# A change to a kernel

A Trainium2 kernel in raw Bass. Each change is traced through the code before it is run; then its result is given, and at the end why.

## The inputs

From the reference program:

~~~python
D_MODEL = 1024
BATCH = 1
SEQ = 512
DEPTH = 1
DEC_BATCH = 8
DEC_SEQ = 8
PAST_LEN = 4096
PAGE_SIZE = 128
HG_HEADS = 8
HG_DK = D_MODEL // HG_HEADS
HG_DV = HG_DK
HG_WIDTH = HG_HEADS * HG_DK
HG_CHUNK = 32
NSA_HEADS = 16
NSA_HD = D_MODEL // NSA_HEADS
NSA_KV_HEADS = 4
NSA_GROUP = NSA_HEADS // NSA_KV_HEADS
NSA_WIDTH = NSA_HEADS * NSA_HD
KV_WIDTH = NSA_KV_HEADS * NSA_HD
N_NSA_BRANCH = 3
CMP_BLOCK = 32
SEL_BLOCK = 64
SEL_TOPK = 8
WINDOW = 512
Q_BLOCK = 128
SEL_Q_BLOCK = 64
FORCE_BONUS = 1.0e4
ATT_SCALE = NSA_HD ** -0.5
N_BRANCH = 2
D_FF = 2816
CONV_W = 3
EPS = 1e-6
NEG = -1e30
IN_SPLITS = (HG_WIDTH,) * 4 + (NSA_WIDTH,) + (KV_WIDTH,) * 6 + (NSA_HEADS * N_NSA_BRANCH, N_BRANCH * D_MODEL)
IN_COLS = sum(IN_SPLITS)
IN_OFFSETS = [int(o) for o in np.cumsum(IN_SPLITS)[:-1]]
kernel_name = 'hybrid_hgrn2_nsa_convffn_step'
_drawn_inputs = setup_inputs
def setup_inputs(seed: int = 0) -> dict:
    key = jax.random.key(seed)
    ks = jax.random.split(key, 24)
    f32 = jnp.float32
    n_pages = PAST_LEN // PAGE_SIZE
    n_used = DEC_BATCH * n_pages
    n_pool = (5 * n_used + 3) // 4
    wb = min(WINDOW, PAST_LEN)
    nrm = lambda k, shape, s: jax.random.normal(k, shape, f32) * s
    page_table = jax.random.permutation(ks[0], n_pool)[:n_used].reshape(DEC_BATCH, n_pages).astype(jnp.int32)
    return {
        'x_prompt': nrm(ks[1], (BATCH, SEQ, D_MODEL), 1.0),
        'x_sample': nrm(ks[2], (DEC_BATCH, DEC_SEQ, D_MODEL), 1.0),
        'cache_cmp_kv': nrm(ks[3], (DEPTH, n_pool, PAGE_SIZE, 2, NSA_KV_HEADS, NSA_HD), 1.0),
        'cache_sel_kv': nrm(ks[4], (DEPTH, n_pool, PAGE_SIZE, 2, NSA_KV_HEADS, NSA_HD), 1.0),
        'page_table': page_table,
        'state_win_kv': nrm(ks[5], (DEPTH, DEC_BATCH, wb, 2, NSA_KV_HEADS, NSA_HD), 1.0),
        'state_hgrn': nrm(ks[6], (DEPTH, DEC_BATCH, HG_HEADS, HG_DK, HG_DV), 0.5),
        'state_conv': nrm(ks[7], (DEPTH, DEC_BATCH, CONV_W - 1, 2 * D_FF), 1.0),
        'w_in': nrm(ks[8], (DEPTH, D_MODEL, IN_COLS), D_MODEL ** -0.5),
        'hg_lb_logits': nrm(ks[9], (DEPTH + 1, HG_WIDTH), 0.1),
        'hg_norm_g': 1.0 + nrm(ks[10], (DEPTH, HG_DV), 0.05),
        'w_out': nrm(ks[11], (DEPTH, D_MODEL, D_MODEL), D_MODEL ** -0.5),
        'w_up': nrm(ks[12], (DEPTH, D_MODEL, 2 * D_FF), D_MODEL ** -0.5),
        'conv_w': nrm(ks[13], (DEPTH, CONV_W, 2 * D_FF), 0.5),
        'conv_b': nrm(ks[14], (DEPTH, 2 * D_FF), 0.01),
        'w_down': nrm(ks[15], (DEPTH, D_FF, D_MODEL), D_FF ** -0.5),
        'g_pre_mix': 1.0 + nrm(ks[16], (DEPTH, D_MODEL), 0.05),
        'g_post_mix': 1.0 + nrm(ks[17], (DEPTH, D_MODEL), 0.05),
        'g_pre_ffn': 1.0 + nrm(ks[18], (DEPTH, D_MODEL), 0.05),
        'g_post_ffn': 1.0 + nrm(ks[19], (DEPTH, D_MODEL), 0.05),
    }
def setup_inputs(seed=0):
    import zlib
    import numpy as np
    out = dict(_drawn_inputs(seed))
    spreads = {}
    factors = {'conv_b': 6.082}
    for name, (base, spread) in spreads.items():
        noise = np.random.default_rng([zlib.crc32(name.encode()), seed]).standard_normal(out[name].shape)
        drawn = base * np.exp(spread * noise) if base else spread * noise
        out[name] = __import__('jax').numpy.asarray(drawn.astype(out[name].dtype))
    for name, factor in factors.items():
        out[name] = (out[name] * factor).astype(out[name].dtype)
    return out
~~~

## The kernel

This version passes the check below. Parts that the changes do not touch are left out, as marked.

~~~python
import numpy as np
import concourse.bass as bass
from concourse import mybir
from contextlib import ExitStack
F32 = mybir.dt.float32
BF16 = mybir.dt.bfloat16
U32 = mybir.dt.uint32
I32 = mybir.dt.int32
ALU = mybir.AluOpType
ACT = mybir.ActivationFunctionType
AX = mybir.AxisListType
P = 128
D = 1024
T = 512
SB = 8
ST = 8
S = SB * ST
N = T + S
NHF = N // 2
KD = D // P
PT = T // P
TT = PT + 1
# ... lines 23 to 32 left out
NPG = 32
# ... lines 34 to 57 left out
B_NG = B_NQ + 4
B_MG = B_NG + 1
# ... lines 60 to 63 left out
PGC = 4
NPC = NPG // PGC
NC = NPC + 2
LAG = NC + 6
K_POOL = (0, 1, 2)
KAHEAD, VAHEAD = 4, 3
NKR, NVR = 6, 5
def wait(eng, semaphore, value):
    if value > 0:
        eng.wait_ge(semaphore, value)
def build(nc, x_p, x_s, cache_c, cache_s, ptab, win_kv, st_hg, st_cv, w_in, lb_lg, hg_g, w_out, w_up,
# ... lines 75 to 77 left out
    with ctx:
# ... lines 79 to 90 left out
        scanm = sb("scanm", [P, N])
# ... lines 92 to 130 left out
        def view(n, start=None):
            a = at[0] if start is None else start
            at[0] = a + n
            assert at[0] <= M, (at[0], M)
            return mem[:, a:a + n]
        hT = view(KD * N).rearrange("p (k n) -> p k n", n=N)
        a_ohg = at[0]
        ohg = view(KD * N).rearrange("p (k n) -> p k n", n=N)
        wring = view(NSLOT * KD * WB)
        wslot = [wring[:, s * KD * WB:(s + 1) * KD * WB] for s in range(NSLOT)]
# ... lines 141 to 149 left out
        qb, gb, eb, rb, fb, xb = [[view(N) for _ in range(2)] for _ in range(6)]
        vt = [view(TT * P).rearrange("p (i c) -> p i c", c=P) for _ in range(2)]
        vm = [view(CPT * P).rearrange("p (c v) -> p c v", v=P) for _ in range(PT)]
# ... lines 153 to 157 left out
        dec = [view(NCH + SB) for _ in range(2)]
        st = view((NCH + 1) * P).rearrange("p (c v) -> p c v", v=P)
        s0s = [view(SB * P).rearrange("p (b v) -> p b v", v=P) for _ in range(2)]
        s1s = view(SB * P).rearrange("p (b v) -> p b v", v=P)
        at[0] = a_h
        xt = [view(D) for _ in range(TT)]
        xn = [view(D) for _ in range(2)]
# ... lines 165 to 168 left out
        onsa = view(KD * N).rearrange("p (k n) -> p k n", n=N)
        kT = view(4 * N).rearrange("p (b g n) -> p b g n", b=2, g=2)
# ... lines 171 to 174 left out
        a_d = at[0]
        nqT = view(KD * N).rearrange("p (k n) -> p k n", n=N)
        pr = [[view(T) for _ in range(2)] for _ in range(2)] + [[view(T), scanm[:, 0:T]]]
        pT = [[view(T).rearrange("p (j t) -> p j t", t=P) for _ in range(2)] for _ in range(2)]
# ... lines 179 to 181 left out
        at[0] = a_d
# ... lines 183 to 185 left out
        nr = NSLOT * KD * WB // (PGC * KV)
        ering = [wring[:, s * PGC * KV:(s + 1) * PGC * KV].rearrange("p (g c) -> p g c", c=KV)
                 for s in [(B_MG % NSLOT * (nr // NSLOT) + i) % nr for i in range(nr)]]
        ering += [view(PGC * KV).rearrange("p (g c) -> p g c", c=KV) for _ in range(NKR + NVR - len(ering))]
        kTs = [view(2 * PGC * P).rearrange("p (g n) -> p g n", g=2) for _ in range(2)]
        pTs = [view(PGC * P).rearrange("p (j q) -> p j q", q=P)]
        kring, vring = ering[0:NKR], ering[NKR:]
# ... lines 193 to 198 left out
        psm, psg, pscT = view(P), view(P), [view(P) for _ in range(2)]
        pair, imp, imr, pen32 = view(NSB), view(NSB + 1), view(NSB + 1), view(NSB + 1)
        penq = [view(NSB + 1) for _ in range(2)]
        assert at[0] <= a_d
        a_x1 = a_kvt - SB * 2 * KV
        at[0] = a_x1
        x1 = view(TT * D).rearrange("p (i c) -> p i c", c=D)
        gqm, gqf = view(D), view(D)
        a_f = at[0]
        xr = [view(D) for _ in range(2)]
        hn = [view(D) for _ in range(2)]
        assert at[0] <= a_r
        at[0] = a_r + KD * N
# ... lines 212 to 218 stand in the diff
        EXT = EXS + SB * (ST + 2)
        ext = [[view(EXT) for _ in range(2)] for _ in range(2)]
        CVW = EXT - 2
        cva = [[view(EXT) for _ in range(2)] for _ in range(2)]
        sge = [view(EXT) for _ in range(2)]
        cog = [view(2 * (2 + 2 * SB)) for _ in range(2)]
        NCO = 2 + 2 * SB
        cvx = view(2 * FF)
        cvi, cvo = cvx[0:2 * SB, :], cvx[32:32 + NCO, :]
        tw = [view(KD // 2 * NHF, a_ohg + q * KD // 2 * NHF).rearrange("p (k n) -> p k n", n=NHF) for q in range(4)]
# ... lines 229 to 235 left out
        s4m = weights4(junk2[:, 0:4 * P])
# ... lines 237 to 240 left out
        ps = ctx.enter_context(nc.psum_tensor("ps", [P, 8, 512], F32))
# ... lines 242 to 316 left out
        pg_k = [sem(f"pg_k{i}") for i in range(NKR)]
        pg_g = [sem(f"pg_g{i}") for i in range(NKR)]
        pg_v = [sem(f"pg_v{i}") for i in range(NVR)]
        ek_ok = sem("ek_ok")
# ... lines 321 to 343 left out
        ons_ok = sem("ons_ok")
        mge_ok = sem("mge_ok")
        mp = sem("mp")
        mg_a = sem("mg_a")
        mg_v = sem("mg_v")
        ms_ok = sem("ms_ok")
        mt_ok = sem("mt_ok")
        u_hT = sem("u_hT")
# ... lines 352 to 379 left out
        def wcols(b):
# ... lines 381 to 394 left out
            if b < B_MG:
                return [(s[:, 0:KD * NH * BR].rearrange("p (k c) -> p k c", c=NH * BR),
                         w_in3[:, :, O_NG:O_NG + NH * BR])]
            if b < B_WO:
                o = O_MG + WB * (b - B_MG)
# ... lines 400 to 416 left out
        def pu(u):
            return ps[:, 2 * (u % 2):2 * (u % 2) + 2, 0:NHF]
        def halves(v):
            return v.rearrange("p (a n) -> p a n", a=2)
        def block_used(b):
# ... lines 422 to 427 left out
            if b < B_MG:
                return proj, U_NG + 1
            if b < B_WO:
                return mp, 7 * (b - B_MG) + 7
# ... lines 432 to 440 left out
        def hquads():
            return hT[:, 0:4, 0:NHF], hT[:, 0:4, NHF:N], hT[:, 4:8, 0:NHF], hT[:, 4:8, NHF:N]
        NPR = T - NHF
        def ext_n1(e):
            return e[:, 2 + NHF:2 + T], e[:, EXS:EXT].rearrange("p (b t) -> p b t", t=ST + 2)[:, :, 2:2 + ST]
        def n1_parts(v):
            return v[:, 0:NPR], v[:, NPR:NHF].rearrange("p (b t) -> p b t", t=ST)
# ... lines 448 to 453 left out
        STEPS = [(i, gp, r, br) for i in range(PT) for gp in range(2) for r in range(R) for br in range(2)]
# ... lines 455 to 459 left out
        def lands(ring, pages, window):
            n = []
            for kq in range(SB * (NPC + 1)):
                n.append((n[kq - ring] if kq >= ring else 0) + 16 * (pages if kq % (NPC + 1) < NPC else window))
            return n
        kland, gland = lands(NKR, PGC - len(K_POOL), 1), lands(NKR, len(K_POOL), 0)
        vland = lands(NVR, PGC, 1)
        def v_used(kq):
            bb, cc = divmod(kq - NVR, NPC + 1)
            return NC * bb + cc + 1
# ... lines 470 to 472 left out
        def _(sp):
            def weights(b):
                if b >= NSLOT:
                    sp.wait_ge(*block_used(b - NSLOT))
                for dst, src in wcols(b):
                    sp.dma_start(dst, src).then_inc(w_in_s[b % NSLOT], 16)
# ... lines 479 to 482 left out
            for k, a in enumerate((g_pm, g_pf)):
# ... lines 484 to 488 left out
            weights(0)
            weights(1)
# ... lines 491 to 493 left out
            for b in range(2, B_MG):
                weights(b)
# ... lines 496 to 501 left out
            def e_load(kq, what, pages):
                b, c = divmod(kq, NPC + 1)
                ring, sems = ((kring, pg_k), (vring, pg_v))[what]
                slot, signal = ring[kq % len(ring)], sems[kq % len(ring)]
                if c == NPC:
# ... lines 507 to 522 left out
            for s in range(NC * SB + LAG):
                b, c = divmod(s + KAHEAD, NC)
                if b < SB and c <= NPC:
                    kq = b * (NPC + 1) + c
                    if kq >= KAHEAD:
                        wait(sp, ek_ok, kq - NKR + 1)
                        e_load(kq, 0, K_SP)
                b, c = divmod(s + VAHEAD - LAG, NC)
                if 0 <= b < SB and c <= NPC:
                    kq = b * (NPC + 1) + c
# ... lines 533 to 541 stand in the diff
            sp.wait_ge(ons_ok, 1)
            sp.dma_start(gqm, g_qm.to_broadcast([P, D])).then_inc(par_in, 16)
            sp.dma_start(gqf, g_qf.to_broadcast([P, D])).then_inc(par_in, 16)
            sp.dma_start(cvi, st_cv.rearrange("l b w c -> (l b w) c")).then_inc(cvi_in, 16)
            for b in range(B_MG + NKR // 2 + 1, B_UP):
                weights(b)
            for i in range(TT):
                wait(sp, x1_ok, i - 1)
                sp.dma_start(xr[i % 2][0:TR[i], :], xrows(i)).then_inc(xr_in[i % 2], 16)
            for b in range(B_UP, B_ALL):
                weights(b)
# ... lines 553 to 564 left out
        def _(pool):
# ... lines 566 to 584 left out
            c(g.memset(scanm[:, T:N].rearrange("p (c t) -> p c t", t=ST)[:, :, 0:1], 0.0))
# ... lines 586 to 598 left out
            def gather(n):
                for _ in range(n):
# ... lines 601 to 641 left out
            def e_gather(kq):
                b, c = divmod(kq, NPC + 1)
                for j in K_POOL:
                    i = b * NPG + c * PGC + j
                    pool.indirect_dma_start(kring[kq % NKR][:, j, :], None, pool_rows,
                                            bass.IndirectOffsetOnAxis(sidx[:, i:i + 1], 0)).then_inc(pg_g[kq % NKR], 16)
# ... lines 648 to 650 left out
            for m, (i, gp, r, br) in enumerate(STEPS):
# ... lines 652 to 658 left out
            for s in range(NC * SB + LAG):
                b, c = divmod(s + KAHEAD, NC)
                if b < SB and c < NPC:
                    kq = b * (NPC + 1) + c
                    if kq >= KAHEAD:
                        wait(pool, ek_ok, kq - NKR + 1)
                        e_gather(kq)
            pool.wait_ge(es_ok, NC * SB)
            for q in range(KD):
                b = B_MG + q
# ... lines 669 to 672 left out
                g.tensor_tensor(s1m[q % 2], a21, a22, ALU.add).then_inc(ms_ok, 1)
# ... lines 674 to 679 left out
            def sums_w(j):
# ... lines 681 to 685 left out
                g.tensor_tensor(s1w[j % 2], a21, a22, ALU.add).then_inc(sw_s, 1)
# ... lines 687 to 713 left out
        def _(act):
            a = nc.scalar
            n_a = [0]
            def link(ins):
                ins.then_inc(a_dn, 1)
                n_a[0] += 1
                act.wait_ge(a_dn, n_a[0])
# ... lines 721 to 736 left out
            def h_sig(h, k, buf):
# ... lines 738 to 741 left out
                a.activation(halves(buf[h % 2]), pu(u), ACT.Sigmoid).then_inc(eq_ok, 1)
            def h_ef(h):
# ... lines 744 to 746 left out
                a.activation(halves(eb[h % 2]), pu(u), ACT.Sigmoid, scale=-1.0).then_inc(ef_ok, 1)
# ... lines 748 to 751 left out
            def h_v(h):
# ... lines 753 to 756 left out
                a.activation(vt[h % 2][0:S, PT, :], ps[0:S, b0 + 1, 0:P], ACT.Copy).then_inc(vt_ok, 1)
# ... lines 758 to 763 left out
            def h_ktok(h):
# ... lines 765 to 767 left out
                a.activation(ktok_s[0:S, :], ps[0:S, 6, 0:P], ACT.Copy).then_inc(ktok_ok, 1)
            def h_osq(h):
                act.wait_ge(o_ok, h + 1)
                a.activation(fb[h % 2][:, 0:T], ps[:, 7, :], ACT.Square)
                a.activation(fb[h % 2][:, T:N], ps[:, 6, 192:192 + S], ACT.Square).then_inc(osq_ok, 1)
            def h_rs(h):
# ... lines 774 to 776 left out
                link(a.activation(halves(q), ps[:, 4:6, 0:NHF], ACT.Ln, scale=1.0 / P, bias=epsc[:, :]))
                a.activation(q, q, ACT.Exp, scale=-0.5).then_inc(ors_ok, 1)
            def kv_rows(u):
                p, k = divmod(u - U_KV, 5)
                unit(u)
                if k < 4:
                    c0, i = (2 * p + k // 2) * KV, 2 * (k % 2)
                    ins = a.activation(kvt[:, i:i + 2, c0:c0 + KV], ps[:, 2 * (u % 2):2 * (u % 2) + 2, 0:KV], ACT.Copy)
                else:
                    for e in range(2):
                        c0 = (2 * p + e) * KV
                        ins = a.activation(kvt[0:S, PT, c0:c0 + KV], ps[64 * e:64 * e + S, 2 * (u % 2), 0:KV], ACT.Copy)
# ... lines 789 to 817 left out
            for k, (op, os) in enumerate(((cmp_p, cmp_s), (sel_p, sel_s), (win_p, None))):
# ... lines 819 to 827 left out
            for u in range(U_KT, U_CM):
                br, gp = divmod(u - U_KT, 2)
                unit(u)
                a.activation(kT[:, br, gp, 0:T], ps[:, 2 * (u % 2), :], ACT.Copy)
                a.activation(kT[:, br, gp, T:N], ps[:, 2 * (u % 2) + 1, 0:S], ACT.Copy).then_inc(kT_ok, 1)
            for u in range(U_NQ, U_NG):
                unit(u)
                a.activation(halves(nqT[:, u - U_NQ, :]), pu(u), ACT.Copy, scale=SCALE).then_inc(nq_ok, 1)
            unit(U_NG)
            for i in range(TT):
                ins = a.activation(gate[0:TR[i], i, :], ps[0:TR[i], 2 * (U_NG % 2), i * NH * BR:(i + 1) * NH * BR], ACT.Sigmoid)
# ... lines 839 to 842 left out
            def c_evac(i):
# ... lines 844 to 846 left out
                a.activation(pcT[i % 2], ps[:, 7, :].rearrange("p (g t) -> p g t", t=P), ACT.Copy).then_inc(cpT_ok, 1)
            c_exp(0)
            for n in range(NU + TLAG):
# ... lines 850 to 858 left out
                if m >= 0:
# ... lines 860 to 864 left out
                    a.activation(pT[m % 2][0][:, 0:i + 1, :], ps[:, 4, 0:(i + 1) * P].rearrange("p (j t) -> p j t", t=P),
                                 ACT.Copy).then_inc(pT_ok[0], 1)
                if n % NQ == NQ - 3 and n < NU - 3:
                    c_exp(n // NQ + 1)
            def e_c2(b):
                act.wait_ge(c1_ok, b + 1)
                a.activation(kcs, cbank[:, 0:2 * P].rearrange("p (g n) -> p g n", g=2), ACT.Copy, scale=1.0 / CB).then_inc(c2_ok, 1)
# ... lines 872 to 874 left out
            def e_c7(b):
                act.wait_ge(c7_ok, b + 1)
                if b >= 2:
                    act.wait_ge(epv_ok, NC * (b - 2) + 1)
                a.activation(pscT[b % 2], cbank[:, 384:512], ACT.Copy).then_inc(c10_ok, 1)
            def e_exp(b, ks):
                for k in ks:
                    if k == 0:
                        act.wait_ge(enm_ok, b + 1)
                    for q, (o, n) in enumerate(PIECES[k]):
# ... lines 885 to 895 left out
            for s in range(NC * SB + LAG):
                b, c = divmod(s, NC)
                if b < SB and c <= NPC:
                    kq = b * (NPC + 1) + c
                    act.wait_ge(ek_ok, kq + 1)
                    if kq >= 2:
                        bb, cc = divmod(kq - 2, NPC + 1)
                        act.wait_ge(es_ok, NC * bb + cc + 1)
                    a.activation(kTs[kq % 2], ps[:, 0:2, :], ACT.Copy).then_inc(ekT_ok, 1)
                m = s - LAG
                if m >= 0:
                    bb, cc = divmod(m, NC)
# ... lines 908 to 910 left out
                    if cc < NC - 1:
                        ins = a.activation(pTs[m % 2], src, ACT.Copy)
                    else:
                        ins = a.activation(pTs[m % 2][0:S, 0:2, :], src[0:S, 0:2, :], ACT.Copy)
                    ins.then_inc(epT_ok, 1)
                if b + 1 < SB:
                    if c == 3:
                        e_c2(b + 1)
                    if c == 5:
                        e_c5(b + 1)
                    if c == 7:
                        e_c7(b + 1)
# ... lines 923 to 938 stand in the diff
                w = WSEQ.index(("wo", i)) % 4
                act.wait_ge(wo_ok, i + 1)
                if i < PT:
                    link(a.activation(junk2[0:n].rearrange("p (a c) -> p a c", a=2), ps[0:n, 2 * w:2 * w + 2, :], ACT.Square,
                                      accum_out=st_ss[0:n, 1, i:i + 1]))
                else:
                    a.activation(wtail[0:S, 0:512], ps[0:S, 2 * w, :], ACT.Copy)
                    link(a.activation(wtail[0:S, 512:D], ps[64:64 + S, 2 * w, :], ACT.Copy))
                    link(a.activation(junk2[0:n], wtail[0:n], ACT.Square, accum_out=st_ss[0:n, 1, i:i + 1]))
                factor(n, st_ss[0:n, 1, i:i + 1], st_rs[0:n, 1, i:i + 1])
                act.wait_ge(x1_ok, i + 1)
                link(a.activation(junk2[0:n], x1[0:n, i, :], ACT.Square, accum_out=st_ss[0:n, 2, i:i + 1]))
                factor(n, st_ss[0:n, 2, i:i + 1], st_rs[0:n, 2, i:i + 1])
            act.wait_ge(hT_ok, 2 * TT)
            for x in range(2):
                for y in range(2):
                    a.activation(ext[x][y][:, 0:2], ones[:, 0:2], ACT.Copy, scale=0.0)
            def f_out(j):
                act.wait_ge(cot_ok, j + 1)
                a.activation(cvo.rearrange("p (a c) -> p a c", a=2)[:, :, j * P:(j + 1) * P],
                             ps[0:NCO, 6 + j % 2, 0:2 * P].rearrange("p (a c) -> p a c", a=2), ACT.Copy).then_inc(cvo_ok, 1)
# ... lines 960 to 963 left out
            def sigmoid(j):
                act.wait_ge(cnv_ok, j + 1)
                a.activation(sge[j % 2][:, 0:CVW], cva[j % 2][0][:, 0:CVW], ACT.Sigmoid).then_inc(sg_ok, 1)
            act.wait_ge(cin_ok, 1)
            for j in range(NF):
# ... lines 969 to 971 left out
                for x in range(2):
                    es = ext[j % 2][x][:, EXS:EXT].rearrange("p (b t) -> p b t", t=ST + 2)
                    a.activation(es[:, :, 0:2], hist(j, x).rearrange("p (b w) -> p b w", w=2), ACT.Copy)
                act.wait_ge(pp, 7 * j + 1)
                a.activation(e0[:, 2:2 + NHF], ps[:, 0, 0:NHF], ACT.Copy).then_inc(up_a, 1)
# ... lines 977 to 980 left out
                a.activation(e0[:, 2:2 + NHF], ps[:, 0, 0:NHF], ACT.Copy).then_inc(up_a, 1)
# ... lines 982 to 991 left out
            for h in range(2):
                for i in range(TT):
# ... lines 994 to 997 left out
                    if i == PT:
                        rows = fo[0:n, i, :] if h == 0 else ftail[0:n]
                        a.activation(rows[:, 0:256], ps[0:n, bank, 0:256], ACT.Copy)
                        link(a.activation(rows[:, 256:512], ps[64:64 + n, bank, 0:256], ACT.Copy))
                        k = 0 if h == 0 else 3
                        a.activation(junk3[0:n, 0:512], rows, ACT.Square, accum_out=st_ss[0:n, k, i:i + 1]).then_inc(fo_ok, 1)
                    elif h == 0:
                        a.activation(junk3[0:n, 0:512], ps[0:n, bank, :], ACT.Square, accum_out=st_ss[0:n, 0, i:i + 1])
                        a.activation(fo[0:n, i, :], ps[0:n, bank, :], ACT.Copy).then_inc(fo_ok, 1)
# ... lines 1007 to 1012 left out
        def _(dve):
# ... lines 1014 to 1018 left out
            def link(ins):
                mark(ins)
                dve.wait_ge(v_dn, n_v[0])
# ... lines 1022 to 1032 left out
            def tile_out(i, pairn, gcol, count):
# ... lines 1034 to 1036 left out
                v.tensor_tensor(hT[:, :, i * P:i * P + n], src, par[:, gcol:gcol + 8].unsqueeze(2).to_broadcast([P, KD, n]),
# ... lines 1038 to 1047 left out
            link(v.tensor_scalar(ptf[:, :], ptf[:, :], 32.0, q8f[:, 0:1], ALU.mult, ALU.add))
            link(v.tensor_copy(q4f[:, :], q4i[:, :]))
            link(v.tensor_copy(ptc, ptb))
            v.tensor_scalar(sidx[:, :], ptc, 2.0 * P, q4f[:, 0:1], ALU.mult, ALU.add)
            for q in range(8):
                ins = v.tensor_scalar(pidx[:, :, q], ptf[:, :], float(q), None, ALU.add)
            ins.then_inc(idx_ok, 1)
            dve.wait_ge(actc, 1)
            link(v.tensor_tensor(lbt[:, 0, :], lbt[:, 1, :], lbt[:, 2, :], ALU.add))
            link(v.reciprocal(lbt[:, 0, :], lbt[:, 0, :]))
            link(v.tensor_tensor(lb[:, :], lbt[:, 1, :], lbt[:, 0, :], ALU.mult))
            link(v.tensor_scalar(oml[:, :], lb[:, :], -1.0, 1.0, ALU.mult, ALU.add))
# ... lines 1060 to 1066 left out
            v.tensor_scalar(cpen[:, :, :], cm01[:, :, :], -NEG, NEG, ALU.mult, ALU.add)
            v.tensor_reduce(rmat[:, :], ident[:, :].rearrange("p (g r t) -> p g t r", g=G, r=R), AX.X, ALU.add)
# ... lines 1069 to 1083 left out
            def rowsum(n):
                for _ in range(n):
# ... lines 1086 to 1095 left out
                    else:
                        link(ins)
                        link(v.tensor_tensor(acc[:, 0:4 * KV], acc[:, 0:4 * KV], acc[:, 4 * KV:8 * KV], ALU.add))
                        v.tensor_tensor(cmt[:, b, :], acc[:, 0:2 * KV], acc[:, 2 * KV:4 * KV], ALU.add).then_inc(cg_used, 1)
# ... lines 1100 to 1153 left out
            def head_out(h):
# ... lines 1155 to 1159 left out
                v.tensor_tensor(ohg[:, h, :], q, gb[h % 2], ALU.mult).then_inc(ohg_ok, 1)
# ... lines 1161 to 1224 left out
            def heads_out(m):
                i, gp, r, _ = STEPS[m]
# ... lines 1227 to 1229 left out
                v.tensor_copy(onsa[p0:p0 + 64, h // 2, i * P:(i + 1) * P], ps[0:64, 6, 0:P])
                v.tensor_copy(onsa[p0:p0 + 64, h // 2 + 2, i * P:(i + 1) * P], ps[64:128, 6, 0:P]).then_inc(on_ok, 1)
# ... lines 1232 to 1264 left out
            def e_c6(b):
# ... lines 1266 to 1271 left out
                v.tensor_tensor(pair, pv2[:, :, 0], pv2[:, :, 1], ALU.add).then_inc(c6_ok, 1)
            def e_c8(b):
# ... lines 1274 to 1279 left out
                link(v.tensor_scalar(imp[0:q, 0:1], cbank[0:q, 0:1], BONUS, None, ALU.add))
# ... lines 1281 to 1288 left out
            def e_scale(b, pieces):
                for k in pieces:
                    for q, (a, n) in enumerate(PIECES[k]):
# ... lines 1292 to 1294 left out
            def e_out(b):
                dve.wait_ge(epv_ok, NC * (b + 1))
# ... lines 1297 to 1308 left out
            for s in range(NC * SB + LAG + 1):
                b, c = divmod(s, NC)
                w = sc[b % 2]
                m = s - LAG - 1
                if m >= 0 and m % NC == NC - 1:
                    e_out(m // NC)
                if s == NC * SB + 7:
                    dve.wait_ge(et_ok, NC * (SB - 1))
                    link(v.tensor_tensor(mtw[0], b12, b11, ALU.subtract))
                if s == NC * SB + 8:
                    v.tensor_tensor(mtw[1], b22, mtw[0], ALU.subtract).then_inc(mt_ok, 1)
                if s == NC * SB + 9:
                    v.tensor_tensor(mtw[2], b22, b12, ALU.subtract)
                    dve.wait_ge(mt_ok, 1)
                if s == NC * SB + 10:
                    v.tensor_tensor(mtw[3], b21, mtw[1], ALU.subtract).then_inc(mt_ok, 1)
                if b < SB:
                    x = est[:, b % 2, :]
                    dve.wait_ge(es_ok, s + 1)
                    if b >= 2:
                        dve.wait_ge(et_ok, s - 2 * NC + 1)
                    dve.wait_ge(v_dn, n_v[0])
                    bank = ps[:, 2 + s % 2, :]
                    if c < NPC:
                        link(v.tensor_tensor(w[:, c * 512:(c + 1) * 512].rearrange("p (s k) -> p s k", k=SELB),
                                             bank.rearrange("p (s k) -> p s k", k=SELB),
                                             penq[b % 2][:, 8 * c:8 * c + 8].unsqueeze(2).to_broadcast([P, 8, SELB]), ALU.add))
                        v.tensor_reduce(x[:, c:c + 1], w[:, c * 512:(c + 1) * 512], AX.X, ALU.max).then_inc(esc_ok, 1)
                    elif c == NPC:
                        v.tensor_tensor(w[:, SELW:SELW + ST], bank[:, 0:ST], pen8[:, 1, :], ALU.add)
                        link(v.tensor_copy(w[:, SELW + ST:SELW + WIN], bank[:, ST:WIN]))
                        v.tensor_reduce(x[:, 10:11], w[:, SELW:SELW + WIN], AX.X, ALU.max).then_inc(esc_ok, 1)
                    else:
                        mark(v.tensor_tensor(w[:, NPG * P:SELW], bank[:, 0:S], pnew[:, b, :], ALU.add))
                        link(v.tensor_tensor(w[:, SELW + WIN:SCW], bank[:, S:2 * S], pnew[:, b, :], ALU.add))
# ... lines 1344 to 1348 left out
                if c == 4 and 0 < b <= SB:
                    y = est[:, (b - 1) % 2, :]
                    dve.wait_ge(eex_ok, b)
                    link(v.tensor_reduce(y[:, 20:21], y[:, 14:19], AX.X, ALU.add))
# ... lines 1353 to 1359 left out
                    if c == 4:
                        e_c4(b + 1)
                    if c == 5:
                        e_c6(b + 1)
                    if c == 7:
                        e_c8(b + 1)
                    if c == 9:
                        e_c10(b + 1)
            def swapped():
# ... lines 1369 to 1404 stand in the diff
                    n = TR[i]
                    w = WSEQ.index(("wo", i)) % 4
                    dve.wait_ge(rs_ok, TT + 2 * i + 1)
                    dve.wait_ge(xr_in[i % 2], 16 * (i // 2 + 1))
                    wait(dve, xtr_ok, TT + i - 1)
                    hv = hn[i % 2][0:n]
                    wo = ps[0:n, 2 * w:2 * w + 2, :] if i < PT else wtail[0:n].rearrange("p (a c) -> p a c", a=2)
                    link(v.scalar_tensor_tensor(hv.rearrange("p (a c) -> p a c", a=2), wo,
                                                st_rs[0:n, 1, i:i + 1], gqm[0:n].rearrange("p (a c) -> p a c", a=2), ALU.mult, ALU.mult))
                    v.tensor_tensor(x1[0:n, i, :], hv, xr[i % 2][0:n], ALU.add).then_inc(x1_ok, 1)
# ... lines 1415 to 1425 left out
            def gated(j):
# ... lines 1427 to 1432 left out
                v.tensor_tensor(gT[:, j, T:N].rearrange("p (b t) -> p b t", t=ST), s3, b3, ALU.mult).then_inc(g_ok, 1)
            for j in range(NF):
                e0, e1 = ext[j % 2]
                p6, p5, p4 = [ps[:, q, 0:NHF] for q in (1, 2, 3)]
                u2, c22 = ext_n1(e0), ext_n1(e1)
                p1, u3 = e0[:, 2:2 + NHF], e1[:, 2:2 + NHF]
# ... lines 1439 to 1441 left out
                for o, x, y in zip(u2, n1_parts(p1), n1_parts(p6)):
                    ins = v.tensor_tensor(o, x, y, ALU.add)
# ... lines 1444 to 1447 left out
                v.tensor_tensor(u3, p1, p6, ALU.add).then_inc(up_v, 1)
                dve.wait_ge(up_v, 5 * j + 2)
                for o, x, y in zip(c22, n1_parts(u3), n1_parts(p5)):
                    ins = v.tensor_tensor(o, x, y, ALU.add)
# ... lines 1452 to 1454 left out
                v.tensor_tensor(u3, u3, p4, ALU.add).then_inc(up_v, 1)
                dve.wait_ge(pp, 7 * j + 7)
                for o, y in zip(u2, n1_parts(p5)):
                    ins = v.tensor_tensor(o, o, y, ALU.add)
                ins.then_inc(up_v, 1)
                for x in (1, 0):
                    dve.wait_ge(tap_ok, 2 * j + 2 - x)
                    for q in (1, 2):
                        e, o = ext[j % 2][x][:, q:q + CVW], cva[j % 2][x][:, 0:CVW]
                        k = x * NF + j
                        ins = v.scalar_tensor_tensor(o, e, cpar[:, q, k:k + 1], o, ALU.mult, ALU.add)
# ... lines 1466 to 1471 left out
            def half_sums(i):
                n = TR[i]
                dve.wait_ge(fo_ok, TT + i + 1)
                v.tensor_tensor(st_ss[0:n, 3, i:i + 1], st_ss[0:n, 3, i:i + 1], st_ss[0:n, 0, i:i + 1], ALU.add).then_inc(ssum_ok, 1)
            half_sums(0)
            for i in range(TT):
# ... lines 1478 to 1481 left out
                for h in range(2):
                    src = fo[0:n, i, :] if h == 0 else ps[0:n, (TT + i) % 8, :] if i < PT else ftail[0:n]
                    link(v.scalar_tensor_tensor(ftmp[0:n, :], src, st_rs[0:n, 3, i:i + 1], gqf[0:n, h * 512:(h + 1) * 512], ALU.mult, ALU.mult))
                    ins = v.tensor_tensor(x1[0:n, i, h * 512:(h + 1) * 512], x1[0:n, i, h * 512:(h + 1) * 512], ftmp[0:n, :], ALU.add)
# ... lines 1486 to 1491 left out
        def _(pe):
            t = nc.tensor
            def weights(b):
                pe.wait_ge(w_in_s[b % NSLOT], landed[b])
            def banks_free(u):
# ... lines 1497 to 1517 left out
                else:
                    pe.wait_ge(mge_ok, o - U_MG + 1)
            def feature(u, lhs):
                banks_free(u)
                for a in range(2):
                    for k in range(KD):
                        mm = t.matmul(ps[:, 2 * (u % 2) + a, 0:NHF], lhs(k), hT[:, k, a * NHF:(a + 1) * NHF],
                                      start=(k == 0), stop=(k == KD - 1))
                mm.then_inc(proj, 1)
            def rows(u, k3, b):
                banks_free(u)
                w = wslot[b % NSLOT].rearrange("p (k c) -> p k c", c=WB)
                for a, i in enumerate(range(2 * k3, min(2 * k3 + 2, TT))):
                    n = TR[i]
                    for k in range(KD):
                        mm = t.matmul(ps[0:n, 2 * (u % 2) + a, 0:WB], hT[:, k, i * P:i * P + n], w[:, k, :],
                                      start=(k == 0), stop=(k == KD - 1))
# ... lines 1535 to 1538 left out
            def head_unit(h, k):
                u = b = 4 * h + k
                weights(b)
# ... lines 1542 to 1573 left out
            def h_keys(h):
# ... lines 1575 to 1579 left out
                t.transpose(ps[0:S, 6, 0:P], e[:, T:N], ident[:, :]).then_inc(ktr_ok, 1)
                for i in range(PT):
                    t.matmul(ps[:, 5, i * P:(i + 1) * P], e[:, i * P:(i + 1) * P], x[:, i * P:(i + 1) * P], start=True, stop=True)
                t.matmul(ps[0:S, 6, 128:128 + S], e[:, T:N], x[:, T:N], start=True, stop=True).then_inc(at_ok, 1)
# ... lines 1584 to 1774 left out
            def e_values(m):
                bb, cc = divmod(m, NC)
# ... lines 1777 to 1784 left out
                if cc <= NPC:
                    vq = bb * (NPC + 1) + cc
                    pe.wait_ge(pg_v[vq % NVR], vland[vq])
                if cc <= NPC:
# ... lines 1789 to 1792 left out
                rows_in = P if cc <= NPC else S
                for j, gp, values in parts:
                    mm = t.matmul(obank[gp * S:(gp + 1) * S, 0:P], pTs[m % 2][0:rows_in, j, gp * S:(gp + 1) * S], values,
                                  start=False, stop=(cc == NC - 1 and j == 1), skip_group_check=True)
# ... lines 1797 to 1804 left out
            for s in range(NC * SB + LAG):
                b, c = divmod(s, NC)
                m = s - LAG
                bb, cc = divmod(m, NC)
                keys = b < SB and c <= NPC
                kq = b * (NPC + 1) + c
                if keys:
                    pe.wait_ge(pg_k[kq % NKR], kland[kq])
                    pe.wait_ge(pg_g[kq % NKR], gland[kq])
                    wait(pe, ekT_ok, kq)
                    for gp in range(2):
                        for j in range(PGC):
                            mm = t.transpose(ps[:, gp, j * P:(j + 1) * P], kring[kq % NKR][:, j, gp * P:(gp + 1) * P], ident[:, :])
                    mm.then_inc(ek_ok, 1)
                if m >= 0:
                    pe.wait_ge(epn_ok, NP * bb + min(cc // 2, NP - 1) + 1)
                    wait(pe, epT_ok, m - 1)
                    if cc < NC - 1:
                        o = cc * 512 if cc < NPC else SELW
                        for j in range(PGC):
                            mm = t.transpose(ps[:, 4 + m % 2, j * P:(j + 1) * P], sc[bb % 2][:, o + j * P:o + (j + 1) * P], ident[:, :])
                    else:
                        for j, o in enumerate((NPG * P, SELW + WIN)):
# ... lines 1828 to 1831 left out
                if b < SB:
                    wait(pe, esc_ok, s - 1)
                    for gp in range(2):
# ... lines 1835 to 1839 left out
                        else:
                            for br in range(2):
                                mm = t.matmul(out[:, br * S:(br + 1) * S], qbd[:, b, gp, :], kT[:, br, gp, T:N], start=True, stop=True)
# ... lines 1843 to 1852 left out
            e_values(NC * SB - 1)
# ... lines 1854 to 1860 left out
            def product(bank, lhs, rhs, first, count):
                for k in range(KD // 2):
                    mm = t.matmul(ps[:, bank, 0:NHF], lhs[:, k, :], rhs[:, k, :], start=(first and k == 0),
                                  stop=(k == KD // 2 - 1), skip_group_check=True)
                mm.then_inc(count, 1)
            b11, b12, b21, b22 = hquads()
            pe.wait_ge(ekT_ok, SB * (NPC + 1))
            pe.wait_ge(esc_ok, NC * SB)
            for q in range(KD):
                weights(B_MG + q)
                a11, a12, s3m, a22 = wquads(B_MG + q)
                wait(pe, mg_a, 2 * q)
# ... lines 1873 to 1875 left out
                wait(pe, mg_v, 5 * (q - 1) + 2)
                product(1, s2m[q % 2], mtw[1], True, mp)
                wait(pe, mg_v, 5 * (q - 1) + 5)
                product(2, s1m[q % 2], mtw[0], True, mp)
                pe.wait_ge(mg_a, 2 * q + 1)
                product(0, a12, b21, False, mp)
                pe.wait_ge(ms_ok, 4 * q + 3)
                pe.wait_ge(mt_ok, 2)
                pe.wait_ge(mg_v, 5 * q + 1)
                product(1, s3m, mtw[2], False, mp)
                wait(pe, mg_v, 5 * (q - 1) + 4)
                product(3, a22, mtw[3], True, mp)
                pe.wait_ge(ms_ok, 4 * q + 4)
                pe.wait_ge(mg_v, 5 * q + 3)
# ... lines 1890 to 1896 stand in the diff
                for j in range(NF):
                    for x in range(2):
                        mm = t.transpose(hist(j, x), cvi[:, x * FF + j * P:x * FF + (j + 1) * P], ident[0:2 * SB, 0:2 * SB])
                mm.then_inc(cin_ok, 1)
            for idx, (what, i) in enumerate(WSEQ):
                w = idx % 4
                if idx >= 4:
# ... lines 1904 to 1909 stand in the diff
                    continue
# ... lines 1911 to 1922 stand in the diff
            def cot(j):
                pe.wait_ge(cog_ok, j + 1)
                wait(pe, cvo_ok, j - 1)
                for x in range(2):
                    mm = t.transpose(ps[0:NCO, 6 + j % 2, x * P:(x + 1) * P], cog[j % 2][:, x * NCO:(x + 1) * NCO], ident[:, :])
                mm.then_inc(cot_ok, 1)
            pe.wait_ge(hT_ok, 2 * TT)
            pe.wait_ge(cvi_in, 16)
            for j in range(NF):
                weights(B_UP + j)
# ... lines 1933 to 1957 left out
            for h in range(2):
                if h == 1:
                    pe.wait_ge(cvo_ok, NF)
                for q, (k0, nk) in enumerate(DN_T):
                    b = B_DN + h * len(DN_T) + q
                    weights(b)
                    ws = wslot[b % NSLOT].rearrange("p (k c) -> p k c", c=512)
                    steps = [(k, i) for k in range(k0, k0 + nk) for i in range(TT)]
                    if h == 1 and q == len(DN_T) - 1:
                        steps.sort(key=lambda x: x[1])
                    for k, i in steps:
# ... lines 1969 to 1976 left out
                        else:
                            for e in range(2):
                                mm = t.matmul(ps[64 * e:64 * e + S, bank, 0:256], gT[:, k, T:N], ws[:, k - k0, 256 * e:256 * e + 256],
# ... lines 1980 to 1989 left out
def kernel(**inputs):
# ... lines 1991 to 1998 left out
    for i, shape in enumerate(_OUTS):
# ... lines 2000 to 2003 left out
~~~

## The check

Each version is built for the chip and then run in the instruction-level simulator with its race detector on. The run must end, and the outputs must be finite and agree with the reference within bounds. A version can fail by a data race, a semaphore race, a deadlock, NaN or inf, wrong values, a read of memory that it has not written, or a refusal by the build. The simulator fills memory that was never written with NaN and refuses most reads of bytes that still belong to an earlier tile.

## Change 1, to the kernel above

~~~diff
--- before.py
+++ after.py
@@ -212,7 +212,9 @@
         mgb = [view(N) for _ in range(2)]
         junk2 = view(D)
         wtail = view(D)
-        mtw = [view(KD // 2 * NHF, a_d + q * KD // 2 * NHF).rearrange("p (k n) -> p k n", n=NHF) for q in range(4)]
+        mgb += [view(N) for _ in range(2)]
+        p1b = junk2[:, 4 * P:4 * P + NHF]
+        mtw = [view(KD // 2 * NHF, a_d + P + q * KD // 2 * NHF).rearrange("p (k n) -> p k n", n=NHF) for q in range(4)]
         at[0] = a_f
         gT = view(NF * N).rearrange("p (j n) -> p j n", n=N)
         EXS = 2 + T
@@ -533,9 +535,10 @@
                     if kq >= NVR:
                         sp.wait_ge(epv_ok, v_used(kq))
                     e_load(kq, 1, list(range(PGC)))
-            sp.wait_ge(ek_ok, SB * (NPC + 1))
-            for b in range(B_MG, B_MG + NKR // 2):
-                weights(b)
+                if s == NC * SB:
+                    sp.wait_ge(ek_ok, SB * (NPC + 1))
+                    for b in range(B_MG, B_MG + NKR // 2):
+                        weights(b)
             sp.wait_ge(epv_ok, NC * SB)
             weights(B_MG + NKR // 2)
             sp.wait_ge(eo_ok, SB)
@@ -923,16 +926,17 @@
                 if c < 4 and 0 < b <= SB:
                     e_exp(b - 1, [c] if c < 3 else [3, 4])
             for q in range(KD):
+                m0, m1 = mgb[2 * (q % 2):2 * (q % 2) + 2]
                 act.wait_ge(mp, 7 * q + 1)
-                wait(act, u_hT, 2 * q)
-                a.activation(mgb[0][:, 0:NHF], ps[:, 0, 0:NHF], ACT.Copy).then_inc(mg_a, 1)
+                wait(act, mg_v, 5 * (q - 1) + 2)
+                a.activation(p1b, ps[:, 0, 0:NHF], ACT.Copy).then_inc(mg_a, 1)
                 act.wait_ge(mp, 7 * q + 4)
-                act.wait_ge(mg_v, 5 * q + 2)
-                a.activation(mgb[0][:, 0:NHF], ps[:, 0, 0:NHF], ACT.Sigmoid).then_inc(mg_a, 1)
+                wait(act, u_hT, 2 * (q - 1))
+                a.activation(m0[:, 0:NHF], ps[:, 0, 0:NHF], ACT.Sigmoid).then_inc(mg_a, 1)
                 act.wait_ge(mg_v, 5 * q + 4)
-                a.activation(mgb[1], mgb[1], ACT.Sigmoid).then_inc(mge_ok, 1)
+                a.activation(m1, m1, ACT.Sigmoid).then_inc(mge_ok, 1)
                 act.wait_ge(mg_v, 5 * q + 5)
-                a.activation(mgb[0][:, NHF:N], mgb[0][:, NHF:N], ACT.Sigmoid).then_inc(mge_ok, 1)
+                a.activation(m0[:, NHF:N], m0[:, NHF:N], ACT.Sigmoid).then_inc(mge_ok, 1)
             a.preload_act_table_set("natural_log_exp_and_others")
             for i in range(TT):
                 n = TR[i]
@@ -1369,36 +1373,43 @@
                 dve.wait_ge(sw_ok, 1)
                 v.tensor_copy(onsa[:, :, T:N].rearrange("p k (b t) -> p b k t", t=ST),
                               cbank.rearrange("p (b k t) -> p b k t", k=KD, t=ST)).then_inc(ons_ok, 1)
-            m0, m1 = mgb
+            def merged(q, x):
+                n, m = 2 * q + 1 - x, mgb[2 * (q % 2) + x]
+                j = (2 * q + x) % KD
+                dve.wait_ge(mge_ok, n + 1)
+                if x == 0:
+                    dve.wait_ge(mg_a, 2 * q + 2)
+                if q < KD // 2:
+                    v.tensor_tensor(ohg[:, j, :], ohg[:, j, :], m, ALU.mult).then_inc(u_hT, 1)
+                else:
+                    if q == KD // 2 and x == 1:
+                        dve.wait_ge(ons_ok, 1)
+                        dve.wait_ge(u_hT, KD)
+                    link(v.tensor_tensor(m, onsa[:, j, :], m, ALU.mult))
+                    v.tensor_tensor(ohg[:, j, :], ohg[:, j, :], m, ALU.add).then_inc(u_hT, 1)
             for q in range(KD):
+                m0, m1 = mgb[2 * (q % 2):2 * (q % 2) + 2]
                 p6, p5, p4 = [ps[:, i, 0:NHF] for i in (1, 2, 3)]
-                p1, u2, u3, c22 = m0[:, 0:NHF], m0[:, NHF:N], m1[:, 0:NHF], m1[:, NHF:N]
+                u2, u3, c22 = m0[:, NHF:N], m1[:, 0:NHF], m1[:, NHF:N]
                 dve.wait_ge(mg_a, 2 * q + 1)
                 dve.wait_ge(mp, 7 * q + 2)
-                v.tensor_tensor(u2, p1, p6, ALU.add).then_inc(mg_v, 1)
+                v.tensor_tensor(u2, p1b, p6, ALU.add).then_inc(mg_v, 1)
+                if q >= 1:
+                    merged(q - 1, 1)
+                    merged(q - 1, 0)
                 if q == 1:
                     swapped()
                 dve.wait_ge(mp, 7 * q + 5)
-                v.tensor_tensor(u3, p1, p6, ALU.add).then_inc(mg_v, 1)
+                v.tensor_tensor(u3, p1b, p6, ALU.add).then_inc(mg_v, 1)
                 dve.wait_ge(mg_v, 5 * q + 2)
                 v.tensor_tensor(c22, u3, p5, ALU.add).then_inc(mg_v, 1)
                 dve.wait_ge(mp, 7 * q + 6)
                 v.tensor_tensor(u3, u3, p4, ALU.add).then_inc(mg_v, 1)
+                if q == KD - 1:
+                    merged(q, 1)
                 dve.wait_ge(mp, 7 * q + 7)
                 v.tensor_tensor(u2, u2, p5, ALU.add).then_inc(mg_v, 1)
-                for n, (x, m) in enumerate(((1, m1), (0, m0))):
-                    j = (2 * q + x) % KD
-                    dve.wait_ge(mge_ok, 2 * q + n + 1)
-                    if x == 0:
-                        dve.wait_ge(mg_a, 2 * q + 2)
-                    if q < KD // 2:
-                        v.tensor_tensor(ohg[:, j, :], ohg[:, j, :], m, ALU.mult).then_inc(u_hT, 1)
-                    else:
-                        if q == KD // 2 and x == 1:
-                            dve.wait_ge(ons_ok, 1)
-                            dve.wait_ge(u_hT, KD)
-                        link(v.tensor_tensor(m, onsa[:, j, :], m, ALU.mult))
-                        v.tensor_tensor(ohg[:, j, :], ohg[:, j, :], m, ALU.add).then_inc(u_hT, 1)
+            merged(KD - 1, 0)
             dve.wait_ge(par_in, 16 * 6)
             for i in range(TT + 1):
                 if i < TT:
@@ -1890,7 +1901,8 @@
                 product(2, s4m, b22, False, mp)
                 if q == 0:
                     swap()
-            pe.wait_ge(u_hT, 2 * KD)
+            pe.wait_ge(mg_a, 2 * KD)
+            pe.wait_ge(mg_v, 5 * KD - 1)
             def cin():
                 pe.wait_ge(cvi_in, 16)
                 pe.wait_ge(hT_ok, TT + PT - 1)
@@ -1904,6 +1916,8 @@
                     ww, j = WSEQ[idx - 4]
                     pe.wait_ge(x1_ok if ww == "wo" else hT_ok, j + 1 if ww == "wo" else TT + j + 1)
                 n = TR[i]
+                if idx == 1:
+                    pe.wait_ge(mg_v, 5 * KD)
                 if what == "tr":
                     pe.wait_ge(xn_ok, TT + i + 1)
                     transposes(i, w, hn[i % 2])
@@ -1911,12 +1925,15 @@
                 for b in range(B_WO, B_UP):
                     if i == 0:
                         weights(b)
-                steps = [(a, k) for a in range(2) for k in range(KD)] if i < PT else [(a, k) for k in range(KD) for a in range(2)]
+                order = [0, 1, 2, 3, 4, 5, 7, 6]
+                steps = [(a, k) for a in range(2) for k in order] if i < PT else [(a, k) for k in order for a in range(2)]
                 for a, k in steps:
+                    if i == 0 and a == 0 and k in (0, 7, 6):
+                        pe.wait_ge(u_hT, 2 * KD - (2 if k == 0 else k - 6))
                     ws = wslot[(B_WO + k // 2) % NSLOT].rearrange("p (k c) -> p k c", c=D)
                     out = ps[:, 2 * w + a, :] if i < PT else ps[64 * a:64 * a + S, 2 * w, :]
                     mm = t.matmul(out, ohg[:, k, i * P:i * P + n], ws[:, k % 2, a * 512:(a + 1) * 512],
-                                  start=(k == 0), stop=(k == KD - 1))
+                                  start=(k == 0), stop=(k == order[-1]))
                 mm.then_inc(wo_ok, 1)
                 if i == PT:
                     cin()
~~~

### Trace

1. Hunks in order.
- Views: `mgb` gains two `view(N)` after `wtail` (1152 floats), `p1b = junk2[:, 512:800]`, and `mtw` moves up by P = 128 floats.
- SP: the `ek_ok` wait and the first three `B_MG` weight loads move into the decode loop, at `s == NC * SB`.
- ACT: P1 goes to `p1b`. The sigmoids go to `m0`, `m1` of parity q % 2. Two waits change: `mg_v` for `p1b`, `u_hT` for `m0`.
- DVE: the gating becomes `merged(q, x)`, run one q late, with q = 7 split around the last `u2`.
- PE, before the output projection: the wait `u_hT 2*KD` becomes `mg_a 16` and `mg_v 39`.
- PE, in the projection: `mg_v 40` is waited for at idx 1, the k order becomes 0..5,7,6, and `u_hT` is waited for at k = 0, 7, 6.

2. Does the shifted `mtw` run over live bytes? Each piece is 4*288 = 1152 floats, four are 4608, so the span is a_d+128 to a_d+4736. The views placed at a_d for the decode phase are on left-out lines. The indices used with `sc` give 4096 + 64 + 512 + 64 = 4736 floats per score buffer, so a buffer `sc[0]` at a_d would end exactly where `mtw` ends. DVE writes `mtw[0]` at s = 87 after `dve.wait_ge(et_ok, NC * (SB - 1))`, meaning batch 6, the last user of `sc[0]`, has been transposed; batch 7 uses `sc[1]`. The placement of `sc` itself is not printed.

3. Does the new `mgb` pair meet `mtw` or live data? From `a_r + KD*N` the offsets are: old `mgb` 0..1152, `junk2` to 2176, `wtail` to 3200, new pair to 4352. The value of a_d is left out, so the 128-float gap cannot be checked against it. The first write to the new pair is `u2` at q = 1, which waits for `mp` 9. PE gives that only after its decode loop and `e_values(NC * SB - 1)`, and DVE has passed `e_out(7)` in its own order. ACT first writes there after `mp` 11, which sits behind `mg_v` 3 and 5 from q = 0. Decode readers are therefore behind it.

4. `p1b` is written by ACT at q = 0 after only `mp` 1, without a DVE wait. Which decode bytes are those? They are offsets 1664..1952 from the old `mgb` start. `kT` follows `onsa` directly and is 4*576 = 2304 floats, so if a_r is where `onsa` starts (that line is left out), the bytes are inside `kT`. Its decode readers are PE matmuls, ahead of `mp` 1 on PE. Within `junk2`, `s4m` takes 0..512 and `p1b` 512..800, so those two are disjoint. Left-out neighbours of `s4m` cannot be judged.

5. Reuse of `p1b`. DVE reads it for `u2` (`mg_v` 5q+1) and `u3` (5q+2). ACT rewrites it after `wait(act, mg_v, 5 * (q - 1) + 2)`: q = 1 waits 2, q = 4 waits 17, q = 7 waits 32. Those are exactly the second readers. The data arrives with `mg_a` 2q+1, which DVE waits for. The later Square into `junk2` follows ACT's wait for `mg_v` 40, past the last read at 37.

6. Reuse of the pairs. The first sigmoid at q waits `u_hT` 2(q-1): q = 2 waits 2, both increments of `merged(0)`; q = 7 waits 12, through `merged(5)`. That pair was last read by `merged(q-2)`, so it is free. DVE writes `u2` and `u3` of q after `merged(q-2)`, with its own wait for `mg_v` 5(q-1)+2 between, and that merge had waited for the ACT sigmoids. In `merged`, `m` is complete before the add reads it, through `link`. Reads of `m` precede its later rewrite with several waited operations between.

7. Counts in `merged`. ACT increments `mge_ok` first for m1, then for m0. x = 1 gives n = 2q and waits 2q+1; x = 0 waits 2q+2. The first half of m0 comes from `mg_a` 2q+2, waited for when x = 0. At q = 4, x = 1 the `u_hT` wait is 8, exactly merges 0..3. `swapped()` has run at q = 1, so `ons_ok` can arrive. `ohg` j values are 1,0,3,2,5,4,7,6 twice; the second round is after the wait for 8.

8. Can the delayed merge deadlock? At q = 1 DVE issues `u2` after `mg_a` 3 and `mp` 9. ACT reached `mg_a` 3 after both `mge_ok` increments of q = 0, so `merged(0)` is already satisfied. PE needs `mg_v` 6 for the second bank-1 product, and `u2` precedes the merge. At q = 7, `mg_v` 39 precedes `merged(7, 1)`, which needs `mge_ok` 15 after ACT's wait for 39. Then `u2` gives 40, ACT gives `mge_ok` 16, and `merged(7, 0)` follows. No cycle appears.

9. PSUM within a q. Bank 0 is read at `mg_a` 2q+1 before `product(0, a12, b21, False, mp)`, and at 2q+2 before the next q (`wait(pe, mg_a, 2 * q)`). Bank 1 is guarded by 5q+1 and 5q+2, bank 2 by 5q+3 and 5q+5, bank 3 by 5q+4. These DVE increments keep their numbers, since `merged` increments `u_hT`, not `mg_v`.

10. Projection start. idx 0 uses banks 0 and 1: ACT's last read of bank 0 is `mg_a` 16, DVE's last read of bank 1 is `mg_v` 37, and PE waits for 16 and 39. idx 1 uses banks 2 and 3: bank 3 was finished at 39, bank 2 at 40, and `pe.wait_ge(mg_v, 5 * KD)` stands ahead of both the transpose and the matmul branch. This assumes `WSEQ[0]` is ("wo", 0), as a projection must precede its transposes; the list is left out.

11. Operand waits for i = 0: k = 0 waits 14, after `merged(6)` made j = 5 and 4, so j = 0..5 are final. k = 7 waits 16-1 = 15, the increment of `merged(7, 1)`, j = 7. k = 6 waits 16. `start` holds at k = 0, first in `order`, and `stop` at 6, last. For the tail the two halves lie on partitions 0..63 and 64..127, different quadrants, so one start flag does not clear the other's bits.

12. SP move. At s = 80 V has been requested to position 80+3-16 = 67. `ek_ok` 72 needs PE to pass s = 78, whose value work is at m near 62, so its V pages are already requested. K loads ended at s = 74. No deadlock. The three weight slots hold `kring`'s six entries, given two ring entries per slot; `ek_ok` 72 says every K transpose has read them, and V entries lie beyond. Later V loads keep their `epv_ok` waits.

13. Do earlier weights let Pool run into the decode tail? `pool.wait_ge(es_ok, NC * SB)` remains, which covers `kT` under `s4m`. The locations of `s1m` and `s2m` are left out. The old SP order reached only about `epv_ok` 74 before these loads, so it never protected bytes used to the end.

14. No printed line yields a race, cycle or wrong index. The riskiest new access is the write of `p1b` over decode bytes and its reuse, closed by PE order before `mp` 1 and by `wait(act, mg_v, 5 * (q - 1) + 2)`. What remains is the unseen placement of a_d, `sc` and the Pool sum buffers. The forecast is a pass.

Verdict before the run: it passes the check (chance of passing: 82 in 100).

### Result

The version passed the check. It also gave the right result on a Trainium2 chip.

## Why change 1 passed

A near version failed with a data race:

~~~text
PsumBankConflict: PSUM bank conflict (core 0): PE WRITE(ps) and the earlier Activation READ(ps) both use PSUM bank 0, partitions 0-31, and nothing orders them: the earlier instruction is Activation instruction #654 and engine PE is only synchronized with Activation instructions through #653.
Prior Instruction I-6451 : ACT Activation wait:S[u_hT]>=12 out=[dt.float32@mem_set+36992:[[48892, 128], [1, 288]]] in=[dt.float32@ps_set:[[4096, 128], [1, 288]], 0, 1, 0] func=ActivationFunctionType.Sigmoid  update:S[mg_a]++1
[cut]
~~~

From that version to this one:

~~~diff
--- before.py
+++ after.py
@@ -1902,4 +1902,6 @@
                 if q == 0:
                     swap()
+            pe.wait_ge(mg_a, 2 * KD)
+            pe.wait_ge(mg_v, 5 * KD - 1)
             def cin():
                 pe.wait_ge(cvi_in, 16)
@@ -1915,4 +1917,6 @@
                     pe.wait_ge(x1_ok if ww == "wo" else hT_ok, j + 1 if ww == "wo" else TT + j + 1)
                 n = TR[i]
+                if idx == 1:
+                    pe.wait_ge(mg_v, 5 * KD)
                 if what == "tr":
                     pe.wait_ge(xn_ok, TT + i + 1)
~~~

The easiest place to break was the handover of PSUM banks 0 to 3 from the merge to the output projection. Before the change, PE waited for `u_hT` 2 * KD = 16. That count implied every merge-phase PSUM read was finished, because the last gating waited for `mg_a` 16 and followed `mg_v` 40.

The change lets the projection start at `u_hT` 14, the two increments of `merged(6, ...)`. DVE has waited only for `mg_a` 15 when it issues these, so 14 says nothing about ACT's last Sigmoid of bank 0.

The near version shows this. Its message names a PE write to bank 0 against an ACT Sigmoid read that waits `u_hT>=12` = 2 * (7 - 1) and increments `mg_a`, so it is the q = 7 read. PE had only waited for `mg_a` 15, before `product(0, a12, b21, False, mp)`, hence "only synchronized ... through #653".

`pe.wait_ge(mg_a, 2 * KD)` covers that read. `pe.wait_ge(mg_v, 5 * KD - 1)` covers bank 1 (last read 37) and bank 3 (39). `pe.wait_ge(mg_v, 5 * KD)` at `idx == 1` covers bank 2, last read at 40. Conflicts on banks 1 to 3 without these waits are not run.

The deciding rule, same bank and quadrant needs order, is in the message and in the Trainium skill's page on PSUM.

The trace in hindsight. The forecast was right. Step 10 decided it: it matched `mg_a` 16 to bank 0, `mg_v` 37 to bank 1, 39 to bank 3 and 40 to bank 2. Step 14 called `p1b` the riskiest access, while the near run broke at the handover that step 10 had closed. Steps 2, 3, 4 and 13 rested on left-out placements of a_d, `sc`, a_r and the Pool sum buffers, step 10 on the unseen `WSEQ`, and step 12 on two ring entries per slot. The pass means that these placements caused no fault the check reports, and the right result on the chip agrees; the layout itself stays unprinted.

To carry over. When a late wait on a final result is relaxed so that PE starts the next phase earlier, list every PSUM bank the next matmuls write and find a remaining wait that covers its last ACT and DVE reader, since the old wait may have ordered those reads only by implication.
